# A change to a kernel

A Trainium2 kernel in Tile. Each change is traced through the code before it is run; then its result is given, and at the end why.

## The inputs

From the reference program:

~~~python
D_MODEL = 1024
BATCH = 1
SEQ = 256
DEPTH = 2
GRID_W = 64
Q_BLOCK = 128
EPS = 1e-6
A_HEADS = 8
A_KV_HEADS = 2
A_GROUP = A_HEADS // A_KV_HEADS
A_HEAD_DIM = 64
AXIAL_THETA = 10000.0
B_HEADS = 8
B_QK_DIM = 32
B_V_DIM = 2 * B_QK_DIM
B_ROT_DIM = B_QK_DIM // 4
ROPE_THETA = 500000.0
C_HEADS = 8
C_Q_RANK = 384
C_KV_RANK = 256
C_NOPE_DIM = 64
C_ROPE_DIM = 32
C_V_DIM = 64
MLA_THETA = 10000.0
N_BRANCH = 3
BRANCH_W = 512
D_FF = 4 * D_MODEL
A_Q_W = A_HEADS * A_HEAD_DIM
A_KV_W = A_KV_HEADS * A_HEAD_DIM
B_QK_W = B_HEADS * 2 * B_QK_DIM
B_V_W = B_HEADS * B_V_DIM
GATE_W = N_BRANCH * D_MODEL
IN_SIZES = (A_Q_W, A_KV_W, A_KV_W, B_QK_W, B_QK_W, B_V_W, C_Q_RANK, C_KV_RANK, C_ROPE_DIM, GATE_W)
IN_COLS = A_Q_W + 2 * A_KV_W + 2 * B_QK_W + B_V_W + C_Q_RANK + C_KV_RANK + C_ROPE_DIM + GATE_W
D_POOL = D_MODEL // 2
POOL_WINDOWS = (2, 4, 8, 16)
N_POOL_GROUPS = len(POOL_WINDOWS)
POOL_GROUP = D_POOL // N_POOL_GROUPS
D_ATTN = D_MODEL // 2
HEAD_DIM = 64
TOP_K = 2
def setup_inputs(seed=0):
    out = dict(first_inputs(seed))
    for name, value in second_inputs(seed + 1).items():
        if name != "x":
            out[name + "_2"] = value
    return out
def setup_inputs(seed=0):
    import zlib
    import numpy as np
    out = dict(_drawn_inputs(seed))
    spreads = {}
    factors = {'a_q_norm': 8.0, 'a_k_norm': 8.0, 'b_subln': 3.457, 'c_q_norm': 8.0, 'c_kv_norm': 8.0}
    for name, (base, spread) in spreads.items():
        noise = np.random.default_rng([zlib.crc32(name.encode()), seed]).standard_normal(out[name].shape)
        drawn = base * np.exp(spread * noise) if base else spread * noise
        out[name] = __import__('jax').numpy.asarray(drawn.astype(out[name].dtype))
    for name, factor in factors.items():
        out[name] = (out[name] * factor).astype(out[name].dtype)
    return out
~~~

## The kernel

This version passes the check below. Parts that the changes do not touch are left out, as marked.

~~~python
import math
import numpy as np
import concourse.bass as bass
import concourse.tile as tile
from concourse import mybir
from concourse.bass import ds
F32 = mybir.dt.float32
F32R = mybir.dt.float32r
I32 = mybir.dt.int32
AF = mybir.ActivationFunctionType
OP = mybir.AluOpType
AX = mybir.AxisListType
PSUM = bass.MemoryType.PSUM
# ... lines 14 to 21 stand in the diff
    spec = []
    for l in range(DEPTH):
        spec += [(f"ln1{l}", 8), (f"ln2{l}", 8), (f"aq{l}", 1), (f"ak{l}", 1), (f"sub{l}", 1),
                 (f"cq{l}", 3), (f"ckv{l}", 2), (f"mix{l}", 8), (f"ffn{l}", 8), (f"pool{l}", 4),
                 (f"attn{l}", 4), (f"lam{l}", 128)]
    spec += [("final", 8)]
    for name, w in spec:
        cols[name] = (at, w)
        at += w
    return cols, at
VCOL, VW = _vector_layout()
def _pack_vectors(i):
    v = np.zeros((128, VW), np.float32)
    def put(name, a):
        c, w = VCOL[name]
        v[:, c:c + w] = a
# ... lines 38 to 41 left out
    for l in range(DEPTH):
        put(f"ln1{l}", fm(i["ln1_g"][l]))
        put(f"ln2{l}", fm(i["ln2_g"][l]))
        put(f"aq{l}", twice(i["a_q_norm"][l]))
        put(f"ak{l}", twice(i["a_k_norm"][l]))
        put(f"sub{l}", twice(i["b_subln"][l]))
        put(f"cq{l}", fm(i["c_q_norm"][l]))
        put(f"ckv{l}", fm(i["c_kv_norm"][l]))
        put(f"mix{l}", fm(i["norm_mix_2"][l]))
        put(f"ffn{l}", fm(i["norm_ffn_2"][l]))
        put(f"pool{l}", fm(i["pool_scale_2"][l]))
        put(f"attn{l}", fm(i["attn_gain_2"][l]))
        put(f"lam{l}", np.broadcast_to(np.asarray(i["b_lambda"][l]).reshape(1, 128), (128, 128)))
    put("final", fm(i["final_g"]))
    return v
TABLES = [[("ident", 128)],
# ... lines 58 to 65 stand in the diff
    for _n, _w in _set:
        TCOL[_n] = (_g, _at, _w)
        _at += _w
TSTART.append(_at)
def _angles(pos, dim, theta):
    inv = np.float32(theta) ** (-np.arange(0, dim, 2, dtype=np.float32) / np.float32(dim))
    return pos.astype(np.float32)[:, None] * inv[None, :].astype(np.float32)
def _shape_tables():
    t = np.zeros((128, TSTART[-1]), np.float32)
    def put(name, a, rows=slice(0, 128)):
        _, c, w = TCOL[name]
        t[rows, c:c + w] = a
# ... lines 78 to 89 left out
    ha, hb, hc = (np.zeros((128, c, n), np.float32) for c, n in ((5, 10), (4, 8), (5, 2)))
# ... lines 91 to 99 left out
    for name, f in (("cos", np.cos), ("sin", np.sin)):
        a = np.concatenate([f(row).T, f(row).T, f(col).T, f(col).T])
        put(name + "_a", np.concatenate([a, a]))
        b = np.zeros((32, S), np.float32) + (1.0 if name == "cos" else 0.0)
        b[:8] = np.concatenate([f(b_ang).T, f(b_ang).T])
        put(name + "_b", np.concatenate([b] * 4))
        put(name + "_c", np.concatenate([f(c_ang).T, f(c_ang).T]), slice(64, 96))
    d = pos[:, None] - pos[None, :]
    n = sum((d >= 0) & (d <= w) & (d % dil == 0) for w, dil in ((128, 1), (512, 4), (2048, 16)))
    m = np.where(n > 0, np.log(np.maximum(n, 1).astype(np.float32)), np.float32(-1e30)).astype(np.float32)
# ... lines 110 to 121 stand in the diff
class _Kernel:
    def __init__(self, tc, I, out, dbg=None):
        self.tc, self.nc, self.I, self.out = tc, tc.nc, I, out
        self.dbg = dbg or {}
# ... lines 126 to 128 left out
    def split(self, hi, lo, raw):
        self.nc.scalar.copy(out=hi, in_=raw)
        self.nc.vector.tensor_tensor(out=lo, in0=raw, in1=hi.bitcast(F32), op=OP.subtract)
    def parts(self, kc, n, m=2):
# ... lines 133 to 135 left out
    def weights(self, src, kc, n, swap=False):
        w, kp = self.parts(kc, n, 2 if kc % 2 == 0 else 3)
        for m, (hi, lo) in enumerate(w):
            raw = self.wraw.tile([128, kp, n], F32, name="raw")
# ... lines 140 to 156 left out
    def mm3(self, out, w, x, start, stop, **kw):
        (wh, wl), (xh, xl) = w, x
        mm = self.nc.tensor.matmul
        mm(out, lhsT=wh, rhs=xh, start=start, stop=False, **kw)
        mm(out, lhsT=wh, rhs=xl, start=False, stop=False, **kw)
        mm(out, lhsT=wl, rhs=xh, start=False, stop=stop, **kw)
# ... lines 163 to 166 left out
        ps = self.pmm.tile([128, 2, S], F32, name="mm")
# ... lines 168 to 173 left out
        ps = self.pmm.tile([128, 2, 256], F32, name="mm")
# ... lines 175 to 180 left out
    def bank(self, shape=(128, 2, S)):
        return self.patt.tile(list(shape), F32, name="att")
# ... lines 183 to 185 left out
    def tab(self, name):
        g, c, w = TCOL[name]
        c -= TSTART[g]
        return self.tabs[g][:, c:c + w]
    def load_tables(self, g, pool):
        n = TSTART[g + 1] - TSTART[g]
        self.tabs[g] = pool.tile([128, n], F32, name=f"tabs{g}", tag="tabs")
        self.nc.scalar.dma_start(self.tabs[g], self.I["tables"][:, TSTART[g]:TSTART[g + 1]])
    def rsqrt(self, a, name):
        v = self.nc.vector
        shape = list(a.shape)
# ... lines 197 to 200 left out
        v.tensor_single_scalar(i, a.bitcast(I32), 1, op=OP.logical_shift_right)
        v.tensor_scalar(y.bitcast(I32), i, -1.0, MAGIC, op0=OP.mult, op1=OP.add)
        v.tensor_scalar(h, a, -0.5, None, op0=OP.mult)
        for _ in range(3):
            v.tensor_tensor(out=t, in0=y, in1=y, op=OP.mult)
            v.tensor_tensor(out=t, in0=t, in1=h, op=OP.mult)
            v.scalar_tensor_tensor(out=y, in0=t, scalar=1.5, in1=y, op0=OP.add, op1=OP.mult)
        return y
    def spread(self, r, tag, dst=None):
        ps = self.bank((128, 2, 128))
        for t in range(2):
            self.nc.tensor.transpose(ps[:, t, :], r[:, t:t + 1].to_broadcast([128, 128]), self.tab("ident"))
        dst = dst if dst is not None else self.act.tile([128, S], F32, name=tag)
        self.nc.scalar.copy(out=dst, in_=ps.rearrange("p a b -> p (a b)"))
# ... lines 215 to 221 stand in the diff
                nc.tensor.matmul(ps[:, t:t + 1], lhsT=acc[:, k, 128 * t:128 * t + 128], rhs=self.ones,
                                 start=(k == 0), stop=(k == j - 1))
        a = self.small.tile([128, 2], F32, name=name + "a")
        nc.vector.tensor_scalar(a, ps, 1.0 / n, EPS, op0=OP.mult, op1=OP.add)
        return self.rsqrt(a, name)
    def norm_split(self, x, gain, tag):
# ... lines 228 to 230 left out
        acc = self.tmp.tile([128, 2, S], F32, name="acc", tag="pn")
        for k in range(0, NCK, 2):
            sq = self.tmp.tile([128, 2, S], F32, name="sq2", tag="z")
            dst = acc if k == 0 else sq
# ... lines 235 to 246 left out
    def rotate(self, u, rot, cos, sin, p0=0, p1=128, m=128):
        nc = self.nc
        n = u.shape[1]
        for c in range(0, n, 2):
# ... lines 251 to 254 left out
            cb = cos[p0:p1, None, :].to_broadcast([p1 - p0, w, S])
# ... lines 256 to 260 left out
    def group_rms(self, u, heads, n, groups, name):
# ... lines 262 to 264 left out
        ps = self.bank((n, S))
        for c in range(ch):
            sq = self.tmp.tile([128, S], F32, name="sq")
# ... lines 268 to 270 left out
        nc.scalar.copy(out=ss, in_=ps)
        pt = self.bank((128, 2, n))
        for t in range(2):
            nc.tensor.transpose(pt[:, t, :], ss[:, 128 * t:128 * t + 128], self.tab("ident")[:n, :n])
# ... lines 275 to 279 left out
    def weave(self, *lists):
        order = sorted(((i + 0.5) / len(ts), n, i) for n, ts in enumerate(lists) for i in range(len(ts)))
        for _, n, i in order:
# ... lines 283 to 285 left out
        m = self.small.tile([128, 2], F32, name="mx")
# ... lines 287 to 302 left out
    def transpose_probs(self, p):
        nc = self.nc
        ps = self.bank()
# ... lines 306 to 309 left out
        pt = self.tmp.tile([128, 2, S], F32, name="pt", bufs=2)
        nc.scalar.copy(out=pt, in_=ps)
# ... lines 312 to 324 left out
        nc, I, act, tmp, small = self.nc, self.I, self.act, self.tmp, self.small
# ... lines 326 to 328 left out
        ident = self.tab("ident")
# ... lines 330 to 338 left out
        ps = self.pair(self.wcols(w_in, C_AK, 256), h, NCK, 0)
# ... lines 340 to 351 left out
        ps = self.bank((128, 2, 128))
# ... lines 353 to 356 left out
        ps = self.bank((128, 2, 128))
        for t in range(2):
            nc.tensor.transpose(ps[:, t, :], avT[:, 128 * t:128 * t + 128], ident)
        nc.scalar.copy(out=av, in_=ps)
# ... lines 361 to 366 left out
            raw = self.wraw.tile([128, kp, 160], F32, name="raw")
# ... lines 368 to 373 left out
        ps = self.pmm.tile([128, 2, S], F32, name="mm")
# ... lines 375 to 379 left out
        y, th, parts, c_h = {0: aq}, {}, {}, {}
# ... lines 381 to 416 left out
                ps = self.pmm.tile([128, 2, S], F32, name="mm")
# ... lines 418 to 427 left out
            raw = self.wraw.tile([128, 2, 512], F32, name="raw")
# ... lines 429 to 435 left out
                ps = self.pmm.tile([128, 2, S], F32, name="mm")
# ... lines 437 to 440 left out
            ps = self.pmm.tile([128, 2, 256], F32, name="mm")
# ... lines 442 to 506 left out
                th[n] = act.tile([128, NCK, S], F32, name="th", bufs=2)
# ... lines 508 to 515 left out
                yh = act.tile([128, 4, S], F32R, name="yh", tag="ch")
                yl = act.tile([128, 4, S], F32R, name="yl", tag="clo")
# ... lines 518 to 564 left out
        def up(j):
            ps = self.pair(self.wcols(I["w_ff1"][l], 256 * j, 256), h, NCK, 0)
            a = tmp.tile([128, 2, S], F32, name="fa", tag="rt")
            nc.scalar.activation(a, ps, AF.Relu)
            f2 = tmp.tile([128, 2, S], F32, name="f2", tag="p", bufs=3)
            nc.vector.tensor_tensor(out=f2, in0=a, in1=ps, op=OP.mult)
            fh = tmp.tile([128, 2, S], F32R, name="fh", tag="pt")
            fl = tmp.tile([128, 2, S], F32R, name="fl", tag="pn")
            self.split(fh, fl, f2)
            f[j] = (fh, fl)
            return self.wrows(I["w_ff2"][l], 256 * j, 256)
# ... lines 576 to 583 left out
        acc = [self.pmm.tile([128, 2, S], F32, name="mm") if i < n_mm else self.bank() for i in range(4)]
# ... lines 585 to 603 left out
        acc = self.tmp.tile([128, 2, S], F32, name="acc", tag="pn")
# ... lines 605 to 644 left out
        acc = self.tmp.tile([128, 2, S], F32, name="acc", tag="pn")
# ... lines 646 to 655 left out
    def dilated_head(self, out, q, k, v):
        nc, tmp, small = self.nc, self.tmp, self.small
        ps = self.bank((128, 384))
# ... lines 659 to 661 left out
        nc.vector.scalar_tensor_tensor(out=p, in0=ps, scalar=64 ** -0.5, in1=self.tab("mult"),
                                       op0=OP.mult, op1=OP.add)
        m = small.tile([128, 2], F32, name="mx")
# ... lines 665 to 675 left out
        ps = self.bank((128, 384))
        for i in range(3):
            nc.tensor.transpose(ps[:, 128 * i:128 * i + 128], p[:, 128 * i:128 * i + 128], self.tab("ident"))
        pt = tmp.tile([128, 384], F32, name="dpt", tag="pt")
        nc.scalar.copy(out=pt, in_=ps)
        nc.tensor.matmul(out, lhsT=v(0), rhs=pt[:, 0:256], start=True, stop=False)
        nc.tensor.matmul(out[:, 128:256], lhsT=v(1), rhs=pt[:, 256:384], start=False, stop=True)
    def second_mixer(self, l):
        nc, I, act, x = self.nc, self.I, self.act, self.x
# ... lines 685 to 690 left out
        yh = act.tile([128, NCK, S], F32R, name="y2h", tag="th", bufs=2)
        yl = act.tile([128, NCK, S], F32R, name="y2l", tag="th", bufs=2)
# ... lines 693 to 696 left out
        def heads(c):
            ps = self.bank((128, S))
            for b in range(2):
                hb = slice(64 * b, 64 * b + 64)
# ... lines 701 to 723 left out
    def dense_ffn(self, l):
        nc, I, act, x, tmp = self.nc, self.I, self.act, self.x, self.tmp
        h, r, rb = self.norm_split(x, self.vec(f"ffn{l}"), "n2")
        f = {}
        def up(j):
            pg = self.pair(self.wcols(I["ffn_wg_2"][0], 256 * j, 256), h, NCK, 0)
            g = tmp.tile([128, 2, S], F32, name="sg", tag="rt")
            nc.vector.tensor_tensor(out=g, in0=pg, in1=self.b2(rb), op=OP.mult)
            t = tmp.tile([128, 2, S], F32, name="st", tag="z")
            nc.scalar.activation(t, g, AF.Tanh, scale=0.5)
            nc.vector.scalar_tensor_tensor(out=g, in0=t, scalar=1.0, in1=g, op0=OP.add, op1=OP.mult)
            pu = self.pair(self.wcols(I["ffn_wu_2"][0], 256 * j, 256), h, NCK, 0)
            f2 = tmp.tile([128, 2, S], F32, name="f2", tag="p", bufs=3)
            nc.vector.tensor_tensor(out=f2, in0=g, in1=pu, op=OP.mult)
            fh = tmp.tile([128, 2, S], F32R, name="fh", tag="pt")
            fl = tmp.tile([128, 2, S], F32R, name="fl", tag="pn")
            self.split(fh, fl, f2)
            f[j] = (fh, fl)
            return self.wrows(I["ffn_wd_2"][0], 256 * j, 256)
        def add(j, ps):
            c = slice(2 * j, 2 * j + 2)
            z = tmp.tile([128, 2, S], F32, name="z")
            nc.vector.scalar_tensor_tensor(out=z, in0=ps, scalar=0.5, in1=self.b2(rb), op0=OP.mult, op1=OP.mult)
# ... lines 747 to 757 stand in the diff
        for k in range(0, NCK, 2):
            sq = acc if k == 0 else self.tmp.tile([128, 2, S], F32, name="sq2", tag="z")
# ... lines 760 to 776 stand in the diff
        big = [128, 2, 8, 8]
        def ranks(a, shape, lower):
# ... lines 779 to 798 stand in the diff
        mm(ps[:, 1, :], lhsT=tri, rhs=mask[:, 1, :], start=True, stop=False)
# ... lines 800 to 832 stand in the diff
            ps = ps.rearrange("p a b -> p (a b)")
            if src is xg:
                nc.scalar.activation(hh[:, t, c], ps, AF.Copy, scale=r[:, t:t + 1])
# ... lines 836 to 904 stand in the diff
                src = I[w][0][e, 512 * half:512 * half + 512, c].rearrange("o (k p) c -> p (o k) c", p=128)
                nc.sync.dma_start(raw[:, :, 256 * i:256 * i + 256], src)
            for m in range(2):
                hi = self.wsp.tile([128, 2, 512], F32R, name="hi")
# ... lines 909 to 1004 stand in the diff
                dst = self.y[:, t, 512 * d:512 * d + 512]
                nc.vector.scalar_tensor_tensor(out=dst, in0=ps, scalar=self.gate[:, t, j:j + 1], in1=dst,
                                               op0=OP.mult, op1=OP.add)
    def spilled(self, j):
        nc, I = self.nc, self.I
        mm = nc.tensor.matmul
# ... lines 1011 to 1037 stand in the diff
                    src = I[w][0][e, 512 * half:512 * half + 512, c].rearrange("o (k p) c -> p (o k) c", p=128)
                    nc.sync.dma_start(raw[:, :, 256 * i:256 * i + 256], src)
# ... lines 1040 to 1047 stand in the diff
            nc.scalar.copy(out=th, in_=pt)
            raw = self.wraw.tile([128, 2, D], F32, name="raw")
# ... lines 1050 to 1104 stand in the diff
        nc.vector.tensor_scalar(a, ss, 1.0 / D, EPS, op0=OP.mult, op1=OP.add)
        r = self.rsqrt(a, "ln")
        for t in range(2):
            nc.vector.scalar_tensor_tensor(out=self.y[:, t, :], in0=self.y[:, t, :], scalar=r[:, t:t + 1],
                                           in1=fg, op0=OP.mult, op1=OP.mult)
            nc.sync.dma_start(self.out[0, 128 * t:128 * t + 128, :], self.y[:, t, :])
# ... lines 1111 to 1121 stand in the diff
            with tc.tile_pool(name="mraw", bufs=4) as self.wraw, tc.tile_pool(name="mwsp", bufs=8) as self.wsp:
# ... lines 1123 to 1134 stand in the diff
            nc.scalar.dma_start(self.vecs, I["vectors"])
            self.tabs = {}
            self.load_tables(0, const)
# ... lines 1138 to 1144 stand in the diff
                        tc.tile_pool(name="pmm", bufs=2, space=PSUM) as self.pmm, \
                        tc.tile_pool(name="patt", bufs=6, space=PSUM) as self.patt:
                    self.load_tables(1, self.act)
                    steps = [("x0", lambda: self.first_layer(0)), ("x1", lambda: self.first_layer(1)),
                             ("b1", self.final_norm_first), (None, lambda: self.load_tables(2, self.act)),
# ... lines 1150 to 1177 left out
~~~

## The check

Each version is built for the chip and then run in the instruction-level simulator with its race detector on. The run must end, and the outputs must be finite and agree with the reference within bounds. A version can fail by a data race, a semaphore race, a deadlock, NaN or inf, wrong values, a read of memory that it has not written, or a refusal by the build. The simulator fills memory that was never written with NaN and refuses most reads of bytes that still belong to an earlier tile. Tile gives a tile its slot at its first write; tiles of one tag take their slots in the order in which the code first writes them, while other ready work may be reordered; a deadlock over slots is found when the kernel is built.

## Change 1, to the kernel above

~~~diff
--- before.py
+++ after.py
@@ -14,8 +14,11 @@
 S, D, DEPTH, EPS = 256, 1024, 2, 1e-6
 NCK = D // 128
 MAGIC = 1597463007.0
+PRIO = 1000
 N_EXP, D_FFE = 8, 3584
-CAPS = (192, 192, 128, 128, 128, 128, 128, 128)
+CAPS = (192, 192, 128, 128, 128, 128, 64, 64)
+SPILL = (0, 1, 2, 6)
+PHASES = ((0, 7), (1, 6), (2,), (3,), (4,), (5,))
 C_AQ, C_AK, C_BQ, C_BK, C_BV, C_CQ, C_CKV, C_G = 0, 512, 768, 1280, 1792, 2304, 2688, 2976
 def _vector_layout():
     cols, at = {}, 0
@@ -58,8 +61,7 @@
           [("heads_a", 50), ("heads_b", 32), ("heads_c", 10), ("rot_a", 128), ("rot_b", 128), ("rot_c", 128), ("cos_a", 256), ("sin_a", 256), ("cos_b", 256),
            ("sin_b", 256), ("cos_c", 256), ("sin_c", 256)],
           [("mult", 384), ("cnt", 64)],
-          [("tri", 128), ("ones", 128), ("slots", 256), ("pairs", 256), ("lower", 64), ("iota8", 8), ("caps", 8),
-           ("spill", 64)]]
+          [("tri", 128), ("ones", 128), ("slots", 192), ("lower", 64), ("iota8", 8), ("caps", 8)]]
 TCOL, TSTART, _at = {}, [], 0
 for _g, _set in enumerate(TABLES):
     TSTART.append(_at)
@@ -110,12 +112,10 @@
     put("mult", np.concatenate([m[:128, :128], m[128:]], axis=1))
     put("tri", np.triu(np.ones((128, 128), np.float32), 1))
     put("ones", 1.0)
-    put("slots", np.concatenate([np.arange(192), np.arange(128, 192)])[None, :].astype(np.float32))
-    put("pairs", np.concatenate([np.arange(128), np.arange(128)])[None, :].astype(np.float32))
+    put("slots", np.arange(192, dtype=np.float32)[None, :])
     put("lower", np.tril(np.ones((8, 8), np.float32), -1).reshape(1, 64))
     put("iota8", np.arange(8, dtype=np.float32)[None, :])
     put("caps", np.asarray(CAPS, np.float32)[None, :])
-    put("spill", np.arange(64, dtype=np.float32)[None, :])
     cnt = [1.0 / np.minimum(np.arange(16) + 1, w) for w in (2, 4, 8, 16)]
     put("cnt", np.concatenate(cnt)[None, :].astype(np.float32))
     return t
@@ -215,7 +215,7 @@
         return dst
     def token_r(self, acc, n, name, pool=None):
         nc = self.nc
-        ps = pool.tile([128, 2], F32, name="tr") if pool else self.bank((128, 2))
+        ps = pool.tile([128, 2], F32, name="pm") if pool else self.bank((128, 2))
         j = acc.shape[1]
         for t in range(2):
             for k in range(j):
@@ -747,11 +747,13 @@
             nc.vector.tensor_tensor(out=x[:, c], in0=x[:, c], in1=z, op=OP.add)
         self.wide([lambda j=j: up(j) for j in range(11)], lambda k: (f[k // 2][0][:, k % 2], f[k // 2][1][:, k % 2]),
                   add)
+    def mbank(self, shape):
+        return self.pm.tile(list(shape), F32, name="pm")
     def route(self):
-        nc, I, moe, small, x = self.nc, self.I, self.moe, self.small, self.x
+        nc, I, moe, tmp, small, x = self.nc, self.I, self.moe, self.moe_x, self.small, self.x
         ident = self.tab("ident")
         gain = self.vec("ffn1")
-        wr = moe.tile([128, NCK, N_EXP], F32, name="wr")
+        wr = tmp.tile([128, NCK, N_EXP], F32, name="wr")
         nc.scalar.dma_start(wr, I["w_router_2"][0].rearrange("(k p) e -> p k e", p=128))
         xg = self.moe_x.tile([128, NCK, S], F32, name="xg")
         acc = self.moe_x.tile([128, 2, S], F32, name="acc")
@@ -760,17 +762,17 @@
             nc.scalar.activation(sq, x[:, k:k + 2, :], AF.Square)
             if k:
                 nc.vector.tensor_tensor(out=acc, in0=acc, in1=sq, op=OP.add)
-        lg = self.ptr.tile([8, S], F32, name="tr")
+        lg = self.mbank((8, S))
         for k in range(NCK):
             nc.scalar.activation(xg[:, k, :], x[:, k, :], AF.Copy, scale=gain[:, k:k + 1])
             nc.tensor.matmul(lg, lhsT=wr[:, k, :], rhs=xg[:, k, :], start=(k == 0), stop=(k == NCK - 1))
         lgs = small.tile([8, S], F32, name="lgs", bufs=1)
         nc.scalar.copy(out=lgs, in_=lg)
-        r = self.token_r(acc, D, "ln", self.ptr)
-        lt = self.ptr.tile([128, 2, 8], F32, name="tr")
+        r = self.token_r(acc, D, "ln", self.pm)
+        lt = self.mbank((128, 2, 8))
         for t in range(2):
             nc.tensor.transpose(lt[:, t, :], lgs[:, 128 * t:128 * t + 128], ident[:8, :8])
-        L = moe.tile([128, 2, 8], F32, name="L")
+        L = tmp.tile([128, 2, 8], F32, name="L")
         for t in range(2):
             nc.vector.tensor_scalar(L[:, t, :], lt[:, t, :], r[:, t:t + 1], None, op0=OP.mult)
         v = nc.vector
@@ -779,20 +781,20 @@
             n = len(shape)
             row = (a[:, :, None, :] if n == 4 else a[:, None, :]).to_broadcast(shape)
             col = (a[:, :, :, None] if n == 4 else a[:, :, None]).to_broadcast(shape)
-            gt = moe.tile(shape, F32, name=f"gt{n}")
-            eq = moe.tile(shape, F32, name=f"eq{n}")
+            gt = tmp.tile(shape, F32, name=f"gt{n}")
+            eq = tmp.tile(shape, F32, name=f"eq{n}")
             v.tensor_tensor(out=gt, in0=row, in1=col, op=OP.is_gt)
             v.tensor_tensor(out=eq, in0=row, in1=col, op=OP.is_equal)
             v.tensor_tensor(out=eq, in0=eq, in1=lower, op=OP.mult)
             v.tensor_tensor(out=gt, in0=gt, in1=eq, op=OP.add)
-            out = moe.tile(shape[:-1], F32, name=f"rank{n}")
+            out = tmp.tile(shape[:-1], F32, name=f"rank{n}")
             v.tensor_reduce(out=out, in_=gt, axis=AX.X, op=OP.add)
             return out
         lower = self.tab("lower").rearrange("p (e j) -> p e j", e=8)
         rk = ranks(L, big, lower[:, None, :, :].to_broadcast(big))
-        mask = moe.tile([128, 2, 8], F32, name="mask")
+        mask = tmp.tile([128, 2, 8], F32, name="mask")
         v.tensor_scalar(mask, rk, 2.0, None, op0=OP.is_lt)
-        ps = self.ptr.tile([128, 3, 8], F32, name="tr")
+        ps = self.mbank((128, 3, 8))
         mm = nc.tensor.matmul
         tri, ones = self.tab("tri"), self.tab("ones")
         mm(ps[:, 0, :], lhsT=tri, rhs=mask[:, 0, :], start=True, stop=True)
@@ -800,33 +802,34 @@
         mm(ps[:, 1, :], lhsT=ones, rhs=mask[:, 0, :], start=False, stop=True)
         mm(ps[:, 2, :], lhsT=ones, rhs=mask[:, 0, :], start=True, stop=False)
         mm(ps[:, 2, :], lhsT=ones, rhs=mask[:, 1, :], start=False, stop=True)
-        pc = moe.tile([128, 3, 8], F32, name="pc")
+        pc = tmp.tile([128, 3, 8], F32, name="pc")
         v.tensor_copy(pc, ps)
         place = ranks(pc[:, 2, :], [128, 8, 8], lower)
-        oh = moe.tile([128, 8, 8], F32, name="order")
+        oh = tmp.tile([128, 8, 8], F32, name="order")
         v.tensor_tensor(out=oh, in0=place[:, None, :].to_broadcast([128, 8, 8]),
                         in1=self.tab("iota8")[:, :, None].to_broadcast([128, 8, 8]), op=OP.is_equal)
         def by_place(a, name, n=2):
-            m = moe.tile([128, n, 8, 8], F32, name="bp", tag=f"bp{n}", bufs=2)
+            m = tmp.tile([128, n, 8, 8], F32, name="bp", tag=f"bp{n}", bufs=2)
             v.tensor_tensor(out=m, in0=a[:, :, None, :].to_broadcast([128, n, 8, 8]),
                             in1=oh[:, None, :, :].to_broadcast([128, n, 8, 8]), op=OP.mult)
-            out = moe.tile([128, n, 8], F32, name=name)
+            out = (moe if name in ("keyp", "gatep") else tmp).tile([128, n, 8], F32, name=name)
             v.tensor_reduce(out=out, in_=m, axis=AX.X, op=OP.add)
             return out
         ids = by_place(self.tab("iota8")[:, None, :], "ids", 1)
-        idi = moe.tile([128, 8], I32, name="idi")
+        idi = tmp.tile([128, 8], I32, name="idi")
         v.tensor_copy(idi, ids[:, 0, :])
         self.expert = [nc.sync.value_load(idi[0:1, j:j + 1], min_val=0, max_val=N_EXP - 1) for j in range(N_EXP)]
-        key = moe.tile([128, 2, 8], F32, name="key")
+        key = tmp.tile([128, 2, 8], F32, name="key")
         v.scalar_tensor_tensor(out=key, in0=mask, scalar=-4096.0, in1=pc[:, 0:2, :], op0=OP.mult, op1=OP.add)
         v.tensor_scalar(key, key, 4096.0, None, op0=OP.add)
         self.key = by_place(key, "keyp")
         hh = moe.tile([128, 2, D], F32R, name="htm")
         hl = moe.tile([128, 2, D], F32R, name="ltm")
-        y = moe.tile([128, 2, D], F32, name="ytm")
+        y = x.rearrange("p (t k) c -> p t (k c)", t=2)
+        rows = []
         for src, j in [(xg, j) for j in range(4)] + [(x, j) for j in range(4)]:
             t, k0 = j // 2, 4 * (j % 2)
-            ps = self.ptr.tile([128, 4, 128], F32, name="tr")
+            ps = self.mbank((128, 4, 128))
             for k in range(4):
                 nc.tensor.transpose(ps[:, k, :], src[:, k0 + k, 128 * t:128 * t + 128], ident)
             c = slice(128 * k0, 128 * k0 + 512)
@@ -836,69 +839,72 @@
                 v.scalar_tensor_tensor(out=hl[:, t, c], in0=ps, scalar=r[:, t:t + 1],
                                        in1=hh[:, t, c].bitcast(F32), op0=OP.mult, op1=OP.subtract)
             else:
-                nc.scalar.copy(out=y[:, t, c], in_=ps)
+                rows.append((y[:, t, c], ps))
+        for dst, ps in rows:
+            nc.scalar.copy(out=dst, in_=ps)
         self.h, self.y = (hh, hl), y
-        mx = moe.tile([128, 2], F32, name="gmx")
+        mx = tmp.tile([128, 2], F32, name="gmx")
         v.tensor_reduce(out=mx, in_=L, axis=AX.X, op=OP.max)
-        g = moe.tile([128, 2, 8], F32, name="gate")
+        g = tmp.tile([128, 2, 8], F32, name="gate")
         v.tensor_tensor(out=g, in0=L, in1=mx[:, :, None].to_broadcast([128, 2, 8]), op=OP.subtract)
         nc.scalar.activation(g, g, AF.Exp)
         v.tensor_tensor(out=g, in0=g, in1=mask, op=OP.mult)
         v.tensor_reduce(out=mx, in_=g, axis=AX.X, op=OP.add)
         v.reciprocal(mx, mx)
         v.tensor_tensor(out=g, in0=g, in1=mx[:, :, None].to_broadcast([128, 2, 8]), op=OP.mult)
-        v.tensor_scalar(g, g, 0.5, None, op0=OP.mult)
         self.gate = by_place(g, "gatep")
         load = by_place(pc[:, 2:3, :], "loadp", 1)
-        over = moe.tile([128, 8], F32, name="over")
+        over = tmp.tile([128, 8], F32, name="over")
         v.tensor_tensor(out=over, in0=load[:, 0, :], in1=self.tab("caps"), op=OP.is_gt)
-        ov = moe.tile([128, 1], F32, name="ov")
+        ov = tmp.tile([128, 1], F32, name="ov")
         v.tensor_reduce(out=ov, in_=over, axis=AX.X, op=OP.max)
         self.over = moe.tile([128, 1], I32, name="ovi")
         v.tensor_copy(self.over, ov)
-    def one_hot(self, j):
+    def one_hot(self, js):
         v = self.nc.vector
         o = self.mwork.tile([128, 2, 256], F32R, name="onehot", bufs=1)
-        for t in range(2):
-            if CAPS[j] > 128:
-                v.tensor_scalar(o[:, t, :], self.tab("slots"), self.key[:, t, j:j + 1], None, op0=OP.is_equal)
-            else:
-                for a in range(2):
-                    c = slice(128 * a, 128 * a + 128)
-                    v.tensor_scalar(o[:, t, c], self.tab("pairs")[:, c], self.key[:, t, j + a:j + a + 1], None,
-                                    op0=OP.is_equal)
+        at = 0
+        for j in js:
+            for first, n in {192: ((0, 192), (128, 64)), 128: ((0, 128),), 64: ((0, 64), (0, 64))}[CAPS[j]]:
+                for t in range(2):
+                    v.tensor_scalar(o[:, t, at:at + n], self.tab("slots")[:, first:first + n],
+                                    self.key[:, t, j:j + 1], None, op0=OP.is_equal)
+                at += n
         return o
-    def gather(self, j, o):
-        nc = self.nc
-        two = CAPS[j] > 128
-        g = self.mxg.tile([128, NCK, 448 if two else 512], F32R, name="xe")
-        if two:
-            nc.vector.memset(g[:, :, 256:320].bitcast(F32), 0.0)
+    def gather(self, js, o):
+        nc = self.nc
+        cap = CAPS[js[0]]
+        g = self.mxg.tile([128, NCK, {192: 448, 128: 512, 64: 384}[cap]], F32R, name="xe")
+        for z in {192: (256,), 128: (), 64: (0, 192)}[cap]:
+            nc.vector.memset(g[:, :, z:z + 64].bitcast(F32), 0.0)
         for k in range(NCK):
-            ps = self.ptr.tile([128, 2, 256], F32, name="tr")
+            ps = self.mbank((128, 2, 256))
             for a in range(2):
                 for t in range(2):
                     nc.tensor.matmul(ps[:, a, :], lhsT=self.h[a][:, t, 128 * k:128 * k + 128], rhs=o[:, t, :],
                                      start=(t == 0), stop=(t == 1))
-            if two:
-                nc.scalar.copy(out=g[:, k, 0:256].rearrange("p (a c) -> p a c", a=2), in_=ps[:, :, 0:128])
-                nc.scalar.copy(out=g[:, k, 320:448].rearrange("p (a c) -> p a c", a=2), in_=ps[:, :, 128:192])
-            else:
-                nc.scalar.copy(out=g[:, k, :].rearrange("p (a c) -> p a c", a=2), in_=ps)
-        return g
+            def take(d0, n, s0):
+                nc.scalar.copy(out=g[:, k, d0:d0 + 2 * n].rearrange("p (a c) -> p a c", a=2), in_=ps[:, :, s0:s0 + n])
+            for d0, n, s0 in {192: ((0, 128, 0), (320, 64, 128)), 128: ((0, 256, 0),),
+                              64: ((64, 64, 0), (256, 64, 128))}[cap]:
+                take(d0, n, s0)
+        full = lambda h, l: (lambda k: (g[:, k, h:h + 128], g[:, k, l:l + 128]))
+        packed = lambda z: (lambda k: (g[:, k, z + 64:z + 192], g[:, k, z:z + 128]))
+        return {192: [full(0, 128), packed(256)], 128: [full(0, 256), full(128, 384)],
+                64: [packed(0), packed(192)]}[cap]
     def slots_to_tokens(self, o, a):
         nc = self.nc
-        ps = self.ptr.tile([128, S], F32, name="tr")
+        ps = self.mbank((128, S))
         for t in range(2):
             nc.tensor.transpose(ps[:, 128 * t:128 * t + 128], o[:, t, 128 * a:128 * a + 128].bitcast(F32),
                                 self.tab("ident"))
-        ot = self.mwork.tile([128, S], F32R, name="oht", bufs=4)
+        ot = self.mwork.tile([128, S], F32R, name="oht", bufs=6)
         nc.scalar.copy(out=ot, in_=ps)
         return ot
-    def expert_weights(self, j, g):
+    def gate_up(self, j, g):
         nc, I = self.nc, self.I
         e, c = ds(self.expert[j], 1), slice(256 * g, 256 * g + 256)
-        gu, dn = [], []
+        gu = []
         for half in range(2):
             raw = self.wraw.tile([128, 4, 512], F32, name="raw")
             for i, w in enumerate(("moe_wg_2", "moe_wu_2")):
@@ -909,96 +915,89 @@
                 lo = self.wsp.tile([128, 2, 512], F32R, name="lo")
                 self.split(hi, lo, raw[:, 2 * m:2 * m + 2, :])
                 gu.append((hi, lo))
+        return gu
+    def down_rows(self, j, g):
+        nc, I = self.nc, self.I
+        e, c = ds(self.expert[j], 1), slice(256 * g, 256 * g + 256)
         raw = self.wraw.tile([128, 2, D], F32, name="raw")
         nc.sync.dma_start(raw, I["moe_wd_2"][0][e, c, :].rearrange("o (k p) d -> p (o k) d", p=128))
+        dn = []
         for m in range(2):
             hi = self.wsp.tile([128, D], F32R, name="hi")
             lo = self.wsp.tile([128, D], F32R, name="lo")
             self.split(hi, lo, raw[:, m, :])
             dn.append((hi, lo))
-        return gu, dn
-    def silu_mul(self, gp, up, n, tag):
-        nc = self.nc
-        th = self.mwork.tile([n, 256], F32, name="th" + tag)
-        nc.scalar.activation(th, gp, AF.Tanh, scale=0.5)
-        nc.vector.scalar_tensor_tensor(out=th, in0=th, scalar=1.0, in1=gp, op0=OP.add, op1=OP.mult)
+        return dn
+    def silu_mul(self, gp, up, n):
+        nc = self.nc
+        th = self.mwork.tile([n, 256], F32, name="th", bufs=4)
+        nc.scalar.activation(th, gp, AF.Silu)
         nc.vector.tensor_tensor(out=th, in0=th, in1=up, op=OP.mult)
         return th
-    def run_expert(self, j, xa, xb):
+    def up(self, u, gu):
         nc = self.nc
         mm = nc.tensor.matmul
-        y = [self.py.tile([128, 2, 512], F32, name="y") for _ in range(2 if xb else 1)]
-        n_g = D_FFE // 256
-        def up(g):
-            gu, dn = self.expert_weights(j, g)
-            pa = self.pgu.tile([128, 512], F32, name="gu")
-            for k in range(NCK):
-                wh, wl = (t[:, k % 2, :] for t in gu[k // 2])
-                ah, al = xa(k)
-                mm(pa, lhsT=ah, rhs=wh, start=(k == 0), stop=False)
-                mm(pa, lhsT=al, rhs=wh, start=False, stop=False)
-                mm(pa, lhsT=ah, rhs=wl, start=False, stop=(k == NCK - 1))
-            ha = self.silu_mul(pa[:, 0:256], pa[:, 256:512], 128, "a")
-            hb = None
-            if xb:
-                pb = self.pgu.tile([128, 512], F32, name="gu")
-                for k in range(NCK):
-                    wh, wl = (t[:, k % 2, :] for t in gu[k // 2])
-                    bh, bl = xb(k)
-                    mm(pb, lhsT=bh, rhs=wh, start=(k == 0), stop=False)
-                    mm(pb, lhsT=bl, rhs=wl, start=False, stop=(k == NCK - 1))
-                cb = self.mwork.tile([64, 512], F32, name="cb")
-                nc.scalar.copy(out=cb, in_=pb[64:128])
-                nc.vector.tensor_tensor(out=cb, in0=pb[0:64], in1=cb, op=OP.add)
-                hb = self.silu_mul(cb[:, 0:256], cb[:, 256:512], 64, "b")
-            return ha, hb, dn
-        def down(g, ha, hb, dn):
-            ident = self.tab("ident")
-            pt = self.ptr.tile([128, 2, 256], F32, name="tr")
+        ps = self.mbank((128, 512))
+        for k in range(NCK):
+            wh, wl = (t[:, k % 2, :] for t in gu[k // 2])
+            a, b = u["x"](k)
+            if u["packed"]:
+                mm(ps, lhsT=a, rhs=wh, start=(k == 0), stop=False)
+                mm(ps, lhsT=b, rhs=wl, start=False, stop=(k == NCK - 1))
+            else:
+                mm(ps, lhsT=a, rhs=wh, start=(k == 0), stop=False)
+                mm(ps, lhsT=b, rhs=wh, start=False, stop=False)
+                mm(ps, lhsT=a, rhs=wl, start=False, stop=(k == NCK - 1))
+        with self.tc.high_priority(PRIO):
+            if u["packed"]:
+                c = self.mwork.tile([64, 512], F32, name="cb")
+                nc.scalar.copy(out=c, in_=ps[64:128])
+                nc.vector.tensor_tensor(out=c, in0=ps[0:64], in1=c, op=OP.add)
+                return self.silu_mul(c[:, 0:256], c[:, 256:512], 64)
+            return self.silu_mul(ps[:, 0:256], ps[:, 256:512], 128)
+    def turn(self, u, h):
+        nc = self.nc
+        with self.tc.high_priority(PRIO):
+            n = 64 if u["packed"] else 128
+            pt = self.mbank((128, 2, n))
             for k in range(2):
-                nc.tensor.transpose(pt[:, k, 0:128], ha[:, 128 * k:128 * k + 128], ident)
+                nc.tensor.transpose(pt[:, k, :], h[:, 128 * k:128 * k + 128], self.tab("ident")[:n, :n])
+            if u["packed"]:
+                self.hb.append(self.hb.pop(0))
+                t = self.hb[-1]
+                self.split(t[:, :, 64:128], t[:, :, 128:192], pt)
+                return lambda k: (t[:, k, 64:192], t[:, k, 0:128])
             th = self.mwork.tile([128, 2, 128], F32R, name="hth")
             tl = self.mwork.tile([128, 2, 128], F32R, name="htl")
-            self.split(th, tl, pt[:, :, 0:128])
-            if xb:
-                pt = self.ptr.tile([128, 2, 64], F32, name="tr")
-                for k in range(2):
-                    nc.tensor.transpose(pt[:, k, :], hb[:, 128 * k:128 * k + 128], ident[:64, :64])
-                tb = self.hb[g % 2]
-                self.split(tb[:, :, 64:128], tb[:, :, 128:192], pt)
-            for k in range(2):
-                wh, wl = dn[k]
-                for d in range(2):
-                    c = slice(512 * d, 512 * d + 512)
-                    st = dict(start=(g == 0 and k == 0), stop=False)
-                    sp = dict(start=False, stop=(g == n_g - 1 and k == 1))
-                    mm(y[0][:, d, :], lhsT=th[:, k, :], rhs=wh[:, c], **st)
-                    mm(y[0][:, d, :], lhsT=tl[:, k, :], rhs=wh[:, c], start=False, stop=False)
-                    mm(y[0][:, d, :], lhsT=th[:, k, :], rhs=wl[:, c], **sp)
-                    if xb:
-                        mm(y[1][:, d, :], lhsT=tb[:, k, 64:192], rhs=wh[:, c], **st)
-                        mm(y[1][:, d, :], lhsT=tb[:, k, 0:128], rhs=wl[:, c], **sp)
-        last = None
-        for g in range(n_g):
-            cur = up(g)
-            yield None
-            if last:
-                down(g - 1, *last)
-            last = cur
-        down(n_g - 1, *last)
-        yield y
-    def scatter(self, j, y, ots):
+            self.split(th, tl, pt)
+            return lambda k: (th[:, k, :], tl[:, k, :])
+    def down(self, u, t, dn, g):
+        mm = self.nc.tensor.matmul
+        if g == 0:
+            u["y"] = [self.mbank((128, 512)) for _ in range(2)]
+        for k in range(2):
+            wh, wl = dn[k]
+            a, b = t(k)
+            first, last = g == 0 and k == 0, g == D_FFE // 256 - 1 and k == 1
+            for d in range(2):
+                c, y = slice(512 * d, 512 * d + 512), u["y"][d]
+                mm(y, lhsT=a, rhs=wh[:, c], start=first, stop=False)
+                if u["packed"]:
+                    mm(y, lhsT=b, rhs=wl[:, c], start=False, stop=last)
+                else:
+                    mm(y, lhsT=b, rhs=wh[:, c], start=False, stop=False)
+                    mm(y, lhsT=a, rhs=wl[:, c], start=False, stop=last)
+    def scatter(self, j, units):
         nc = self.nc
         for d in range(2):
-            parts = []
-            for p in y:
-                yh = self.mwork.tile([128, 512], F32R, name="ysh")
-                yl = self.mwork.tile([128, 512], F32R, name="ysl")
-                self.split(yh, yl, p[:, d, :])
-                parts.append((yh, yl))
+            terms = []
+            for u in units:
+                yh = self.mwork.tile([128, 512], F32R, name="ysh", bufs=2)
+                yl = self.mwork.tile([128, 512], F32R, name="ysl", bufs=2)
+                self.split(yh, yl, u["y"][d])
+                terms += [(u["ot"], yh), (u["ot"], yl)]
             for t in range(2):
-                ps = self.ptr.tile([128, 512], F32, name="tr")
-                terms = [(ot, q) for ot, pr in zip(ots, parts) for q in pr]
+                ps = self.mbank((128, 512))
                 for i, (ot, q) in enumerate(terms):
                     nc.tensor.matmul(ps, lhsT=ot[:, 128 * t:128 * t + 128], rhs=q, start=(i == 0),
                                      stop=(i == len(terms) - 1))
@@ -1011,27 +1010,27 @@
         v = nc.vector
         ident = self.tab("ident")
         o = self.mwork.tile([128, 2, 64], F32, name="so", tag="onehot", bufs=1)
-        ot = self.mwork.tile([64, S], F32, name="sot", tag="oht", bufs=4)
+        ot = self.mwork.tile([64, S], F32, name="sot", tag="oht", bufs=6)
         kj = self.small.tile([128, 2], F32, name="mx")
         v.tensor_scalar(kj, self.key[:, :, j], -float(CAPS[j]), None, op0=OP.add)
-        ps = self.ptr.tile([64, S], F32, name="tr")
-        for t in range(2):
-            v.tensor_scalar(o[:, t, :], self.tab("spill"), kj[:, t:t + 1], None, op0=OP.is_equal)
+        ps = self.mbank((64, S))
+        for t in range(2):
+            v.tensor_scalar(o[:, t, :], self.tab("slots")[:, :64], kj[:, t:t + 1], None, op0=OP.is_equal)
             nc.tensor.transpose(ps[:, 128 * t:128 * t + 128], o[:, t, :], ident)
         nc.scalar.copy(out=ot, in_=ps)
         xe = self.mxg.tile([128, NCK, 64], F32, name="sx", tag="xe")
         for k in range(NCK):
-            ps = self.ptr.tile([128, 64], F32, name="tr")
+            ps = self.mbank((128, 64))
             for i in range(4):
                 mm(ps, lhsT=self.h[i // 2][:, i % 2, 128 * k:128 * k + 128].bitcast(F32), rhs=o[:, i % 2, :],
                    start=(i == 0), stop=(i == 3))
             nc.scalar.copy(out=xe[:, k, :], in_=ps)
-        y = self.py.tile([64, 2, 512], F32, name="y")
+        y = [self.mbank((64, 512)) for _ in range(2)]
         n_g = D_FFE // 256
         e = ds(self.expert[j], 1)
         for g in range(n_g):
             c = slice(256 * g, 256 * g + 256)
-            pa = self.pgu.tile([64, 512], F32, name="gu")
+            pa = self.mbank((64, 512))
             for half in range(2):
                 raw = self.wraw.tile([128, 4, 512], F32, name="raw")
                 for i, w in enumerate(("moe_wg_2", "moe_wu_2")):
@@ -1040,8 +1039,8 @@
                 for k in range(4):
                     mm(pa, lhsT=xe[:, 4 * half + k, :], rhs=raw[:, k, :], start=(half == 0 and k == 0),
                        stop=(half == 1 and k == 3))
-            h = self.silu_mul(pa[:, 0:256], pa[:, 256:512], 64, "b")
-            pt = self.ptr.tile([128, 2, 64], F32, name="tr")
+            h = self.silu_mul(pa[:, 0:256], pa[:, 256:512], 64)
+            pt = self.mbank((128, 2, 64))
             for k in range(2):
                 nc.tensor.transpose(pt[:, k, :], h[:, 128 * k:128 * k + 128], ident[:64, :64])
             th = self.mwork.tile([128, 2, 64], F32, name="sth", tag="hth")
@@ -1050,55 +1049,70 @@
             nc.sync.dma_start(raw, I["moe_wd_2"][0][e, c, :].rearrange("o (k p) d -> p (o k) d", p=128))
             for k in range(2):
                 for d in range(2):
-                    mm(y[:, d, :], lhsT=th[:, k, :], rhs=raw[:, k, 512 * d:512 * d + 512],
+                    mm(y[d], lhsT=th[:, k, :], rhs=raw[:, k, 512 * d:512 * d + 512],
                        start=(g == 0 and k == 0), stop=(g == n_g - 1 and k == 1))
         for d in range(2):
-            ys = self.mwork.tile([64, 512], F32, name="sy", tag="ysh")
-            nc.scalar.copy(out=ys, in_=y[:, d, :])
+            ys = self.mwork.tile([64, 512], F32, name="sy", tag="ysh", bufs=2)
+            nc.scalar.copy(out=ys, in_=y[d])
             for t in range(2):
-                ps = self.ptr.tile([128, 512], F32, name="tr")
+                ps = self.mbank((128, 512))
                 mm(ps, lhsT=ot[:, 128 * t:128 * t + 128], rhs=ys, start=True, stop=True)
                 dst = self.y[:, t, 512 * d:512 * d + 512]
                 v.scalar_tensor_tensor(out=dst, in0=ps, scalar=self.gate[:, t, j:j + 1], in1=dst,
                                        op0=OP.mult, op1=OP.add)
     def experts(self):
         nc = self.nc
-        self.hb = [self.moe.tile([128, 2, 192], F32R, name=f"hb{i}") for i in range(2)]
+        self.hb = [self.moe.tile([128, 2, 192], F32R, name=f"hb{i}") for i in range(3)]
         for t in self.hb:
             nc.vector.memset(t[:, :, 0:64].bitcast(F32), 0.0)
-        ready, pending = {}, []
-        def prepare(j):
-            o = self.one_hot(j)
-            g = self.gather(j, o)
-            if CAPS[j] > 128:
-                ready[j] = (lambda k: (g[:, k, 0:128], g[:, k, 128:256]),
-                            lambda k: (g[:, k, 320:448], g[:, k, 256:384]),
-                            [self.slots_to_tokens(o, a) for a in range(2)])
-            else:
-                for a in range(2):
-                    c = 128 * a
-                    ready[j + a] = (lambda k, c=c: (g[:, k, c:c + 128], g[:, k, 256 + c:256 + c + 128]), None,
-                                    [self.slots_to_tokens(o, a)])
+        units = {}
+        def prepare(*js):
+            o = self.one_hot(js)
+            for a, x in enumerate(self.gather(js, o)):
+                j = js[min(a, len(js) - 1)]
+                units.setdefault(j, []).append(dict(
+                    j=j, x=x, ot=self.slots_to_tokens(o, a),
+                    packed=CAPS[j] == 64 or (CAPS[j] == 192 and a == 1)))
         prepare(0)
-        for j in range(N_EXP):
-            xa, xb, ots = ready[j]
-            for g, got in enumerate(self.run_expert(j, xa, xb)):
-                if g == 1 and pending:
-                    self.scatter(*pending.pop())
-                if g == 6 and j + 1 < N_EXP and j + 1 not in ready:
-                    prepare(j + 1)
-            pending.append((j, got, ots))
-        self.scatter(*pending.pop())
+        prepare(6, 7)
+        later = {(0, 6): (1,), (1, 3): (2, 3), (2, 8): (4, 5)}
+        n_g = D_FFE // 256
+        turning, downing, dn = None, None, None
+        def second(u, g, t):
+            nonlocal dn
+            mine = units[u["j"]]
+            if u is mine[0]:
+                dn = self.down_rows(u["j"], g)
+            self.down(u, t, dn, g)
+            if g == n_g - 1 and u is mine[-1]:
+                self.scatter(u["j"], mine)
+        for p, js in enumerate(PHASES):
+            for g in range(n_g):
+                if (p, g) == (4, 0):
+                    self.fg = self.mxg.tile([128, D], F32, name="fg", tag="xe")
+                    fin = self.I["final_norm_2"]
+                    nc.scalar.dma_start(self.fg, bass.AP(tensor=fin.tensor, offset=fin.offset, ap=[[0, 128], [1, D]]))
+                if (p, g) in later:
+                    prepare(*later[p, g])
+                for j in js:
+                    gu = self.gate_up(j, g)
+                    for u in units[j]:
+                        h = self.up(u, gu)
+                        t = turning and (*turning[:2], self.turn(turning[0], turning[2]))
+                        if downing:
+                            second(*downing)
+                        turning, downing = (u, g, h), t
+        t = self.turn(turning[0], turning[2])
+        second(*downing)
+        second(*turning[:2], t)
     def finish(self):
         nc = self.nc
-        fg = self.mxg.tile([128, D], F32, name="fg", tag="xe")
-        fin = self.I["final_norm_2"]
-        nc.scalar.dma_start(fg, bass.AP(tensor=fin.tensor, offset=fin.offset, ap=[[0, 128], [1, D]]))
+        fg = self.fg
         ss = self.small.tile([128, 2], F32, name="mx")
         sd = self.small.tile([128, 2, 2], F32, name="fs")
         for t in range(2):
             for d in range(2):
-                sq = self.mwork.tile([128, 512], F32, name="fsq", tag="ysh")
+                sq = self.mwork.tile([128, 512], F32, name="fsq", tag="ysh", bufs=2)
                 nc.scalar.activation(sq, self.y[:, t, 512 * d:512 * d + 512], AF.Square, accum_out=sd[:, t, d:d + 1])
         nc.vector.tensor_tensor(out=ss, in0=sd[:, :, 0], in1=sd[:, :, 1], op=OP.add)
         a = self.small.tile([128, 2], F32, name="mb")
@@ -1111,11 +1125,10 @@
     def mixture(self):
         tc, nc, I = self.tc, self.nc, self.I
         with tc.tile_pool(name="moe", bufs=1) as self.moe, \
+                tc.tile_pool(name="msmall", bufs=2) as self.small, \
                 tc.tile_pool(name="mwork", bufs=2) as self.mwork, \
-                tc.tile_pool(name="mxg", bufs=2) as self.mxg, \
-                tc.tile_pool(name="ptr", bufs=2, space=PSUM) as self.ptr, \
-                tc.tile_pool(name="pgu", bufs=2, space=PSUM) as self.pgu, \
-                tc.tile_pool(name="py", bufs=2, space=PSUM) as self.py:
+                tc.tile_pool(name="mxg", bufs=3) as self.mxg, \
+                tc.tile_pool(name="pm", bufs=8, space=PSUM) as self.pm:
             self.load_tables(3, self.moe)
             with tc.tile_pool(name="moe_x", bufs=1) as self.moe_x, tc.tile_pool(name="mtmp", bufs=2) as self.tmp:
                 self.route()
@@ -1123,12 +1136,12 @@
                 self.experts()
                 flag = nc.values_load(self.over[0:1, 0:1], min_val=0, max_val=1)
                 with tc.If(flag > 0):
-                    for j in range(3):
+                    for j in SPILL:
                         self.spilled(j)
                 self.finish()
     def build(self, stop=None, start=None):
         tc, nc, I = self.tc, self.nc, self.I
-        with tc.tile_pool(name="const", bufs=1) as const, tc.tile_pool(name="small", bufs=4) as self.small:
+        with tc.tile_pool(name="const", bufs=1) as const:
             self.x = const.tile([128, NCK, S], F32, name="xT")
             nc.sync.dma_start(self.x, I["xT"].rearrange("(k p) t -> p k t", p=128))
             self.vecs = const.tile([128, VW], F32, name="vecs")
@@ -1138,7 +1151,8 @@
             self.ones = const.tile([128, 1], F32, name="ones")
             nc.vector.memset(self.ones, 1.0)
             if start != "moe":
-                with tc.tile_pool(name="wraw", bufs=5) as self.wraw, \
+                with tc.tile_pool(name="small", bufs=4) as self.small, \
+                        tc.tile_pool(name="wraw", bufs=5) as self.wraw, \
                         tc.tile_pool(name="wsp", bufs=6) as self.wsp, \
                         tc.tile_pool(name="act", bufs=1) as self.act, \
                         tc.tile_pool(name="tmp", bufs=2) as self.tmp, \
~~~

### Trace

1. Hunks in order.
- Constants: `CAPS` ends 64, 64; `SPILL`, `PHASES`, `PRIO` are new.
- Tables: `slots` is 192 wide; `pairs` and `spill` are dropped.
- `token_r`, `mbank`: all mixture PSUM tiles use tag `pm`, 8 bufs; `ptr`, `pgu`, `py` are removed.
- `route`: temporaries move to `moe_x`; `y` becomes a view of `x` with deferred copies; the gate's 0.5 is removed.
- `one_hot`, `gather`, `oht` bufs 6: new layouts by capacity.
- `gate_up`, `down_rows`, `up`, `turn`, `down`, `scatter`: a three-stage pipeline; `Silu` replaces tanh.
- `spilled`: `pm` tiles, `slots[:, :64]`.
- `experts`: three `hb` tiles, phases, `fg` loaded at (4,0) under tag `xe`.
- Pools: `msmall` bufs 2, `mxg` bufs 3; `small` is scoped to the first part.

2. Can the alias of `y` on `x` overwrite unread data? `y[:, t, :]` covers chunks 4t..4t+3 of `x`. The four x transposes (j = 0..3) are all traced before `for dst, ps in rows`, so every read of `x` precedes the writes, and both are accesses of one tile. Four `pm` banks are held of 8. Columns `128*k0..+512` stay within 1024. Closed by the deferral.

3. Do values leave `moe_x` safely? `keyp`, `gatep`, `htm`, `ltm` and `ovi` stay in `moe`. `idi` is read by `value_load` inside `route`. `loadp` is consumed there too. No later reader names a `moe_x` tile.

4. Scale. Old: `(tanh(g/2)+1)*g = 2*silu(g)`, with gate × 0.5. New: `silu(g)` with the gate unhalved, in both paths. The product is equal. In `silu_mul` the VectorE op has at most one PSUM input (`up`), which is legal. ScalarE and VectorE touch the same bank of one tile, which Tile serialises.

5. `one_hot` and `gather` by capacity.
- 192: columns 0:192 hold slots 0..191, and 192:256 hold slots 128..191, the old table. `take` writes 0:256 and 320:448; the memset covers 256:320. `packed(256)` gives `[hi|lo]` = 320:448 and `[0|hi]` = 256:384.
- 128 pair: j at 0:128, j+1 at 128:256. `full(0,256)` and `full(128,384)` pick hi and lo correctly.
- (6,7): expert 6 at 0:64 and 64:128, expert 7 at 128:192 and 192:256. Zeros sit at 0:64 and 192:256, data at 64:192 and 256:384, so all 384 columns are written.
- The duplicate halves make `ot` rows 0..63 and 64..127 both map to the slots. Packed `down` puts hi·wh in rows 0..63 and lo·wh + hi·wl in rows 64..127, and the scatter sums them.
- `js[min(a, len(js)-1)]` assigns the units correctly.

6. Is `SPILL` complete? The loads sum to 512 and are sorted by place. Place 3 ≤ 128, place 7 ≤ 64, and place 6 ≤ 73, so place 6 spills at most 9. Places 0 and 1 spill ≤ 64. Place 2 ≤ 170 spills ≤ 42. All fit the 64 spill slots.

7. PSUM count in phase 0, units A (0a), B (0b), C (7). The y banks number 6, leaving 2. The `up` bank is freed by `silu_mul` or the `cb` add, which need only earlier work. `pt` is freed by `split`. In `prepare`, each bank is freed by a ScalarE copy.
- Phase boundary: at (1,0,1a), turn(C13) and down(B13) run, then `scatter(0)` takes a spare bank per t and frees 4 banks. At (1,0,1b), down(C13) and `scatter(7)` free 2 more. At (1,0,6), `y` of 1a is first written.
- The old and new y banks never exceed 6.

8. `dn` is shared through `nonlocal`. The `second` calls run in unit order A, B, C: A loads `dn`, B reuses it, C loads its own. `hth`/`htl` (2 bufs) live from turn to the next step's down, so at most two are alive. In phase 0 the `hb` rotation is used by B and C. A tile is rewritten three packed turns later, after its down, and columns 0:64 stay zero.

9. Weight slots: `wsp` has 8 per tag. `gate_up(0)` takes 4 `hi`, held until up(B). In step A, `down_rows` for the previous B is not needed, since its `dn` (2, loaded one step earlier) is still live. That makes 6. In step B, after up(B), `dn` for C takes 2, reaching at most 8 with everything older already consumable. `gate_up(7)` waits only on slots whose readers are earlier in the trace. `wraw` slots free on `split`. No cycle forms.

10. Tag `xe`, 3 slots. g0 and g67 are allocated first, and g1 at (0,6) makes 3. At (1,3), g23 takes g0's slot, whose last read was at (0,13). At (2,8), g45 arrives after g67 and g1 ended in phase 1. At (4,0), g23 is finished after phase 3, leaving g45 and `fg`. `spilled` needs one `sx` at a time beside `fg`. `fg` is written unconditionally before `finish` reads it.

11. Tag `oht`, 6 slots. There are 4 at the start and 6 at (0,6). Three are freed at (1,0), and (1,3) returns the count to 5 (6, 1a, 1b, 2, 3). The scatters of 1 and 6 land at (2,0) and (2,1), before (2,8) adds two. The peak is 6. `onehot` (1 buf) is released inside each `prepare`.

12. `ysh`/`ysl`, 2 bufs: a scatter of two units holds exactly 2 per d. `msmall`, 2 bufs: in `finish`, `mx`, `fs` and `mb` are each used once. The tile lines of `rsqrt` are left out (197 to 200), and the printed lines show no tag with more than two live tiles.

13. Accumulation groups. Each `y[d]` now owns a bank, with `start=first` at g = 0, k = 0. In `gather`, group a = 1 starts after a = 0 stops. The Trainium skill, "PSUM — Partial Sum Buffer", states that a start clears bits, not data, so a = 0 survives.

14. SBUF per partition in the expert phase, in KiB:
- `x` 8, `vecs` and `ident` about 2.
- `moe`: h 16, hb 4.5, tables about 2.
- `mxg` 3×16 = 48.
- `mwork`: onehot 2, oht 6, th 4, cb 4, hth/htl 4, ysh/ysl 8, making 28.
- `mraw` 4×8 = 32; `mwsp` 2×8×4 = 64.
- The total is about 205 against about 208, close enough to need bytes.

15. Bytes. `VW` = 2×176 + 8 = 360, so 1440, or 1536 if padded to 128 B. With that padding the terms are 8192 + 1536 + 512 + 128 (const), 16384 + 4608 + 2176 (528×4 padded) + 384 (moe), 49152, 28672, 32768 and 65536, summing to 210048. `msmall` has about ten tags × 2 × 128 = 2560, plus `lgs` at 1024, giving 213632 if each small tile pads to 128 B. With 32 B padding the small items shrink by about 2300, to about 211300. The Trainium skill, "SBUF — State Buffer", gives about 208 KiB. The margin rests on the padding and on left-out tile lines. Against the old version, `mxg` adds 16 KiB, while `ytm` (8), the temporaries (about 4) and part of `small` are released, so net growth is a few KiB.

16. Weighing. No certain fault appears in values, ordering or slots. The space total is marginal, so a build refusal is the main risk. The riskiest new access is the write into `x` through `y`, closed by `rows.append((y[:, t, c], ps))` deferring the copies. The forecast is a pass.

Verdict before the run: it passes the check (chance of passing: 66 in 100).

### Result

The version deadlocked.

~~~text
DeadlockException: Deadlock detected!
Tile sx_26345 (needed by I-26334, BassTileConditionalBlock from kernel.py::1138) is waiting for a slot of tag 'xe' of pool 'mxg' (bufs=3); only 1 of that tag's slots is held (by fg_23979), but this control-flow block can't start until as many are free as its body uses.
If the tiles on a line above must be live at the same time, raise bufs= for their tag or give some of them another tag.
  line 1188, in kernel: with tile.TileContext(nc) as tc:
~~~

## Trying a fix

The message says the conditional block of line 1138, `with tc.If(flag > 0):`, cannot start: `sx_26345` of its body wants tag `xe` of pool `mxg` (bufs=3), and `fg_23979` holds one slot. The body runs `spilled(j)` for four places, and each traces one `sx`, so the body rotates through all three slots and they must be free together. Change 1 loads `fg` at (4, 0) under `tag="xe"`, while its last reader stands in `finish`, behind the block. Neither can go first. Step 10 counted one `sx` at a time beside `fg`. One repair gives `fg` a slot that the body never asks for. Tag `hi` of `wsp` fits: its slots are 4 KiB, the size of `fg`, and `spilled` takes no `wsp` tile, so the early load stays and no space is added.

~~~diff
--- before.py
+++ after.py
@@ -1090,5 +1090,5 @@
             for g in range(n_g):
                 if (p, g) == (4, 0):
-                    self.fg = self.mxg.tile([128, D], F32, name="fg", tag="xe")
+                    self.fg = self.wsp.tile([128, D], F32, name="fg", tag="hi")
                     fin = self.I["final_norm_2"]
                     nc.scalar.dma_start(self.fg, bass.AP(tensor=fin.tensor, offset=fin.offset, ap=[[0, 128], [1, D]]))
~~~

All three `xe` slots are then free before the conditional block, whose body asks for no `hi`. The new risk is one `hi` slot fewer from (4, 0) on. Seven remain, and the single-unit phases need four for `gate_up` and two for `down_rows`, all read by work traced earlier. The pool stays open through `finish`, and its size is unchanged. A value fault hidden so far could still fail it. Chance of passing: 77 in 100.

The patched version passed the check.

The pass confirms that `fg` on `xe` held up the block; the message never gives the body's count, so three is inferred from two free slots not sufficing. The patch cures the fault and keeps the early load, giving up one `hi` slot of weight buffering from (4, 0). No other printed tile holds a tag of the body across the block. A slot that the body never asks for is not the only cure: with its first write back in `finish`, `fg` would hold no `xe` slot at entry either. The patched version was not run on a chip.

## Why change 1 failed

The deciding rule comes from the message: a control-flow block waits at entry for all the slots that its body uses, and cannot take them one by one as straight-line code does. Before the change the `sx` line and the `xe` tag on `fg` were the same, but `fg` was first written in `finish`, after the block. Both slots were free at entry, and three `sx` tiles passed through them.

On a chip. The build stops while the instructions are being ordered, so no program exists and nothing reaches a chip.

The trace in hindsight. Step 10 went wrong: "`spilled` needs one `sx` at a time beside `fg`." It counted the conditional body like straight-line code, and never asked what `tc.If` demands at entry.

The diff showed the cue. The `fg` load moved from `finish`, after the block, to phase 4, before it, keeping `tag="xe"`. That made it a holder of the tag, live across the block.

Step 16 therefore ranked the wrong risks, and its "No certain fault appears in values, ordering or slots" is false for slots. Its main one, a refusal for space, did not occur: the message names slots, and the patched version builds with no pool or table changed in size. The subtotal of 210048 in step 15, taken with padding to 128 B, and the counts in steps 6, 7 and 11 recount correctly.

To carry over. When a tile is first written ahead of a `tc.If` block and last read behind it, check whether the body allocates under the same tag. Compare the slots free at entry with all that the body rotates through, not with one tile at a time.
